# A change to a kernel

A Trainium2 kernel in raw Bass. Each change is traced through the code before it is run; then its result is given, and at the end why.

## The inputs

From the reference program:

~~~python
D_MODEL = 2048
BATCH = 1
SEQ = 256
DEPTH = 1
HEAD_DIM = 128
ROPE_THETA = 10000.0
NORM_EPS = 1e-6
Q_BLOCK = 128
NEG_INF = -1e30
TINY = 1e-30
NSA_HEADS = 8
NSA_KV_GROUPS = 2
NSA_HPG = NSA_HEADS // NSA_KV_GROUPS
CMP_BLOCK = 32
CMP_STRIDE = 16
CMP_HIDDEN = 256
SEL_BLOCK = 64
SEL_TOPK = 16
SEL_Q_CHUNK = 32
FORCED_SCORE = 1e4
WINDOW = 512
FOX_HEADS = 8
PEER_HEADS = 8
PEER_N_KEYS = 128
PEER_N_EXPERTS = PEER_N_KEYS * PEER_N_KEYS
PEER_KEY_DIM = 256
PEER_HALF = PEER_KEY_DIM // 2
PEER_TOPK = 16
PEER_TOKEN_CHUNK = 128
NSA_Q_W = NSA_HEADS * HEAD_DIM
NSA_KV_W = NSA_KV_GROUPS * HEAD_DIM
NSA_GATE_W = 3 * NSA_HEADS
FOX_W = FOX_HEADS * HEAD_DIM
IN_WIDTHS = (NSA_Q_W, NSA_KV_W, NSA_KV_W, NSA_KV_W, NSA_KV_W, NSA_KV_W, NSA_KV_W, NSA_GATE_W, FOX_W, FOX_W, FOX_W, FOX_HEADS, D_MODEL, D_MODEL)
IN_TOTAL = sum(IN_WIDTHS)
kernel_name = 'nsa_fox_peer_hybrid_block'
_drawn_inputs = setup_inputs
def setup_inputs(seed: int = 0) -> dict:
    key = jax.random.key(seed)
    ks = jax.random.split(key, 24)
    f32 = jnp.float32
    def nrm(k, shape, scale):
        return jax.random.normal(k, shape, f32) * scale
    return {
        'x': nrm(ks[0], (BATCH, SEQ, D_MODEL), 1.0),
        'norm_mix_gain': 1.0 + nrm(ks[1], (DEPTH, D_MODEL), 0.05),
        'w_in': nrm(ks[2], (DEPTH, D_MODEL, IN_TOTAL), D_MODEL ** -0.5),
        'nsa_gate_bias': nrm(ks[3], (DEPTH, NSA_GATE_W), 0.1),
        'fox_forget_bias': 3.0 + nrm(ks[4], (DEPTH, FOX_HEADS), 0.5),
        'merge_gate_bias': nrm(ks[5], (DEPTH, 2 * D_MODEL), 0.1),
        'k_cmp_pos': nrm(ks[6], (DEPTH, CMP_BLOCK, HEAD_DIM), 0.1),
        'k_cmp_w1': nrm(ks[7], (DEPTH, CMP_BLOCK * HEAD_DIM, CMP_HIDDEN), (CMP_BLOCK * HEAD_DIM) ** -0.5),
        'k_cmp_w2': nrm(ks[8], (DEPTH, CMP_HIDDEN, HEAD_DIM), CMP_HIDDEN ** -0.5),
        'v_cmp_pos': nrm(ks[9], (DEPTH, CMP_BLOCK, HEAD_DIM), 0.1),
        'v_cmp_w1': nrm(ks[10], (DEPTH, CMP_BLOCK * HEAD_DIM, CMP_HIDDEN), (CMP_BLOCK * HEAD_DIM) ** -0.5),
        'v_cmp_w2': nrm(ks[11], (DEPTH, CMP_HIDDEN, HEAD_DIM), CMP_HIDDEN ** -0.5),
        'w_up_nsa': nrm(ks[12], (DEPTH, NSA_Q_W, D_MODEL), NSA_Q_W ** -0.5),
        'w_up_fox': nrm(ks[13], (DEPTH, FOX_W, D_MODEL), FOX_W ** -0.5),
        'w_out': nrm(ks[14], (DEPTH, D_MODEL, D_MODEL), D_MODEL ** -0.5),
        'norm_ffn_gain': 1.0 + nrm(ks[15], (DEPTH, D_MODEL), 0.05),
        'peer_w_query': nrm(ks[16], (DEPTH, D_MODEL, PEER_HEADS * PEER_KEY_DIM), D_MODEL ** -0.5),
        'peer_sub_keys_1': nrm(ks[17], (DEPTH, PEER_HEADS, PEER_N_KEYS, PEER_HALF), PEER_HALF ** -0.5),
        'peer_sub_keys_2': nrm(ks[18], (DEPTH, PEER_HEADS, PEER_N_KEYS, PEER_HALF), PEER_HALF ** -0.5),
        'peer_expert_down': nrm(ks[19], (DEPTH, PEER_N_EXPERTS, D_MODEL), D_MODEL ** -0.5),
        'peer_expert_up': nrm(ks[20], (DEPTH, PEER_N_EXPERTS, D_MODEL), 0.5),
        'norm_final_gain': 1.0 + nrm(ks[21], (D_MODEL,), 0.05),
    }
def setup_inputs(seed=0):
    import zlib
    import numpy as np
    out = dict(_drawn_inputs(seed))
    spreads = {}
    factors = {'nsa_gate_bias': 2.92, 'k_cmp_pos': 4.273}
    for name, (base, spread) in spreads.items():
        noise = np.random.default_rng([zlib.crc32(name.encode()), seed]).standard_normal(out[name].shape)
        drawn = base * np.exp(spread * noise) if base else spread * noise
        out[name] = jnp.asarray(drawn.astype(out[name].dtype))
    for name, factor in factors.items():
        out[name] = (out[name] * factor).astype(out[name].dtype)
    return out
~~~

## The kernel

This version passes the check below. Parts that the changes do not touch are left out, as marked.

~~~python
from contextlib import ExitStack
import numpy as np
import concourse.bass as bass
from concourse import mybir
F32 = mybir.dt.float32
F32R = mybir.dt.float32r
U32 = mybir.dt.uint32
ALU = mybir.AluOpType
ACT = mybir.ActivationFunctionType
AX_X = mybir.AxisListType.X
P = 128
SEQ = 256
D = 2048
HALVES = SEQ // P
HD = 128
ROT = HD // 2
KC = D // P
NSA_H, GROUPS, HPG = 8, 2, 4
FOX_H = 8
CMP_STRIDE, CMP_BLOCK, CMP_HID = 16, 32, 256
NCMP = SEQ // CMP_STRIDE - CMP_BLOCK // CMP_STRIDE + 1
SCALE = float(HD) ** -0.5
# ... lines 23 to 25 left out
GELU_C0, GELU_C1 = 0.7978845608028654, 0.044715
PEER_H, NKEYS, TOPK = 8, 128, 16
SLOTS = PEER_H * TOPK
LOWEST = -3.0e38
# ... lines 30 to 32 left out
CT = {}
def _columns():
    at = 0
# ... lines 36 to 42 left out
def const_table():
    t = np.zeros((P, NCONST + NKEYS), np.float32)
    t[:, NCONST:] = np.arange(NKEYS)
    def put(name, a):
        lo, hi = CT[name]
# ... lines 48 to 57 left out
    end = np.arange(NCMP) * CMP_STRIDE + CMP_BLOCK - 1
# ... lines 59 to 71 left out
KPP = 4
GATES0, UPS0, OUT0, QRY0, NBLK = 11, 19, 23, 27, 31
# ... lines 74 to 76 left out
UNITS = [("fox", h) for h in range(FOX_H)] + [(b, h) for h in range(NSA_H) for b in ("sel", "win")]
NU = len(UNITS)
NSETUP, NLATE = 6, 6
# ... lines 80 to 88 stand in the diff
          k_cmp_w2, v_cmp_pos, v_cmp_w1, v_cmp_w2, w_up_nsa, w_up_fox, w_out, norm_ffn_gain, peer_w_query,
          peer_sub_keys_1, peer_sub_keys_2, peer_expert_down, peer_expert_up, norm_final_gain, consts, out):
    with ExitStack() as ctx:
        def sem(name):
            return ctx.enter_context(nc.semaphore(name))
        base = -(-nc.sbuf_base // 512) * 512
        def at(name, shape, kb, dt=F32):
            n = int(np.prod(shape[1:])) * 4
            assert base + kb * 1024 + n <= nc.sbuf_usable_end, name
            return nc.alloc_sbuf_tensor_at(name, shape, dt, offset=int(base + kb * 1024))
        ct = at("ct", [P, NCONST], 0)
        cols = at("cols", [P, P], 4.5)
        rows = at("rows", [64, 2, P], 5)
# ... lines 102 to 104 left out
        cut = [0]
# ... lines 106 to 114 left out
        def const(name, parts=P):
            lo, hi = CT[name]
            return ct[0:parts, lo:hi]
        ident = const("ident")
# ... lines 119 to 130 left out
        final_row = at("final_row", [P, D], 10)
# ... lines 132 to 136 left out
        xres = at("xres", [P, HALVES, D], 138)
# ... lines 138 to 143 left out
        xn = at("xn", [P, HALVES, D], 162)
# ... lines 145 to 156 left out
        down_rows = [at(f"down_rows{r}", [P, D], 42 + 8 * r if r < 4 else 8 * r - 22) for r in range(RING)]
# ... lines 158 to 161 left out
        val = at("val", [P, HALVES, PEER_H, 2, TOPK], 160)
        ind = at("ind", [P, HALVES, PEER_H, 2, TOPK], 198, U32)
        top = at("top", [P, HALVES, PEER_H, TOPK], 200)
        pos = at("pos", [P, HALVES, PEER_H, TOPK], 201, U32)
        gw = at("gw", [P, HALVES, PEER_H, TOPK], 202)
        eidx = at("eidx", [P, HALVES, SLOTS], 203, U32)
# ... lines 168 to 186 stand in the diff
        ss4 = tile(HALVES, 4)
        wsum = tile(2, PEER_H)
        rms = tile(3 * HALVES)
        rstd = tile(3 * HALVES)
        eps = tile(1)
# ... lines 192 to 217 left out
        psum = ctx.enter_context(nc.psum_tensor("psum", [P, 8, 512], F32))
# ... lines 219 to 227 left out
        act_seq = sem("act_seq")
# ... lines 229 to 236 left out
        squares = sem("squares")
# ... lines 238 to 275 left out
        lo_done = sem("lo_done")
        piece_used = sem("piece_used")
# ... lines 278 to 295 left out
        keyT_done = sem("keyT_done")
        ks_ps = sem("ks_ps")
        topk_read = sem("topk_read")
# ... lines 299 to 311 stand in the diff
        inner_done = sem("inner_done")
        tanh_done = sem("tanh_done")
        w_done = sem("w_done")
        w_ps = sem("w_ps")
        wT_done = sem("wT_done")
        dist_done = sem("dist_done")
        oh2_ready = sem("oh2_ready")
# ... lines 319 to 325 stand in the diff
        c_lo_done = sem("c_lo_done")
        half_summed = sem("half_summed")
        chunk_used = sem("chunk_used")
        row_loaded = sem("row_loaded")
        x2_done = sem("x2_done")
        y_done = sem("y_done")
# ... lines 332 to 340 left out
        def f32(a):
            return a.bitcast(F32)
# ... lines 343 to 347 left out
        SCORE_BANKS = ((2, 3, 6, 7), (4, 5, 6, 7))
# ... lines 349 to 354 left out
        def v_of(kind, h, kb):
            if kind == "fox":
                return vf[:, kb, h * HD:(h + 1) * HD]
            return kvsw[:, kb, ("sel", "win").index(kind), GROUPS + h // HPG, :]
        def head_slot(kind, h):
            return h if kind == "fox" else FOX_H + h
        def o_place(hs):
# ... lines 362 to 367 stand in the diff
            sp.dma_start(x_in[:, 0, :], x_v[:, 0, :]).then_inc(x_loaded[0], 16)
            sp.dma_start(x_in[:, 1, :], x_v[:, 1, :]).then_inc(x_loaded[1], 16)
            for dst, src in ((rows[0:32, 0, :], merge_gate_bias[0].rearrange("(c p) -> c p", p=P)),
                             (rows[32:48, 0, :], norm_mix_gain[0].rearrange("(c p) -> c p", p=P)),
                             (rows[48:64, 0, :], norm_ffn_gain[0].rearrange("(c p) -> c p", p=P)),
                             (rows[0:32, 1, :], k_cmp_pos[0]), (rows[32:64, 1, :], v_cmp_pos[0])):
                sp.dma_start(dst, src).then_inc(setup_loaded, 16)
            def load(b, src, first=False):
                for p in range(PIECES):
                    if not first:
                        sp.wait_ge(lo_done, 4 * (b - 1) + p + 1)
                    sp.dma_start(raw[:, p], src(p)).then_inc(raw_loaded[p], 16)
            def w_in_piece(col):
                return lambda p: w_in_v[:, KPP * p:KPP * p + KPP, col]
            for b in range(GATES0):
                col = W_IN_COL[b]
                if b == CMP_AFTER + 1:
                    for kv, w1 in enumerate((k_cmp_w1, v_cmp_w1)):
                        w1_v = w1[0].rearrange("(r d) h -> d r h", d=HD)
                        for p in range(PIECES):
                            if kv == 0:
                                sp.wait_ge(lo_done, 4 * (b - 1) + p + 1)
                            else:
                                sp.wait_ge(cmp_used, p + 1)
                            sp.dma_start(raw[:, p].rearrange("p k n -> p (k n)").rearrange("p (r h) -> p r h", h=CMP_HID),
                                         w1_v[:, 8 * p:8 * p + 8, :]).then_inc(raw_loaded[p], 16)
                    for p in range(PIECES):
                        sp.wait_ge(cmp_used, PIECES + p + 1)
                        sp.dma_start(raw[:, p], w_in_piece(slice(col, col + 512))(p)).then_inc(raw_loaded[p], 16)
# ... lines 397 to 400 left out
            for c in range(4):
                cs = slice(512 * c, 512 * c + 512)
                load(UPS0 + c, lambda p: (w_un_v if p < 2 else w_uf_v)[:, KPP * (p % 2):KPP * (p % 2) + KPP, cs])
            sp.wait_ge(o_hi_done, 16)
            sp.dma_start(xres[:], x_v).then_inc(xres_loaded, 16)
            for c in range(4):
                cs = slice(512 * c, 512 * c + 512)
                load(OUT0 + c, lambda p: w_out_v[:, KPP * p:KPP * p + KPP, cs])
            for c in range(4):
                cs = slice(512 * c, 512 * c + 512)
# ... lines 411 to 423 stand in the diff
                    sp.wait_ge(y_done, 2 * half + q + 1)
                    sp.dma_start(out_v[:, half, cs], xn[:, half, cs]).then_inc(stored, 16)
            sp.wait_ge(stored, 2 * 16 * HALVES)
        @block.tensor
        def _(pe):
            def mm(*a, **k):
                return nc.tensor.matmul(*a, skip_group_check=True, **k)
            pe.wait_ge(setup_loaded, 16 * NSETUP)
            nc.tensor.transpose(psum[:, 7, 0:64], rows[:, 0, :], ident[0:64, 0:64])
            nc.tensor.transpose(psum[:, 7, 64:128], rows[:, 1, :], ident[0:64, 0:64]).then_inc(cols_ps, 1)
# ... lines 434 to 443 left out
            def nat_piece(hi, lo, p, banks, n=512, kpp=KPP, w0=0):
                for k in range(kpp):
                    kk = kpp * p + k
                    for half in range(HALVES):
# ... lines 448 to 451 left out
                        last = mm(o, act_lo[:, kk, t], hi[:, k, :], start=False, stop=kk == KC - 1)
                return last
            def tr_piece(hi, lo, ahi, alo, k0, bank, nk):
                for k in range(KPP):
                    kk = k0 + k
                    for c in range(4):
                        o = psum[:, bank + c // 2, (c % 2) * SEQ:(c % 2 + 1) * SEQ]
                        cs = slice(c * P, (c + 1) * P)
                        first = kk == 0 and c % 2 == 0
# ... lines 461 to 684 left out
            def key_scores(half, pair):
                for j in range(4 * pair, 4 * pair + 4):
                    last = mm(psum[:, SCORE_BANKS[half][pair], (j % 4) * NKEYS:(j % 4 + 1) * NKEYS],
                              qT[:, j, half * P:(half + 1) * P], keysT[:, j, :], start=True, stop=True)
                return last
            def scores_behind(c):
                def behind(p):
                    if p == 0:
                        pe.wait_ge(actA, QRY0 + c - 8)
                        pe.wait_ge(dveA, QRY0 + c - 8)
                        key_scores(0, c - 1).then_inc(ks_ps, 1)
# ... lines 696 to 702 left out
            pe.wait_ge(actA, NBLK - 8)
            pe.wait_ge(dveA, NBLK - 8)
            key_scores(0, 3).then_inc(ks_ps, 1)
            pe.wait_ge(topk_read, 4)
            for pair in range(4):
                last = key_scores(1, pair)
            last.then_inc(ks_ps, 1)
            def numbers_T(half):
                pe.wait_ge(num_done, half + 1)
                if half > 0:
                    pe.wait_ge(numT_done, half)
                for l in range(2):
                    ins = nc.tensor.transpose(psum[:, 0, l * P:(l + 1) * P], key12[:, l, :], ident)
                ins.then_inc(num_ps, 1)
            def weights_T(half):
# ... lines 718 to 736 stand in the diff
                for q in range(2):
                    spread(i * 2 + q, 0, q)
            weights_T(1)
            with pe.Fori(NB // 2, NB) as i:
                for q in range(2):
# ... lines 742 to 766 stand in the diff
            def seq(ins):
                ins.then_inc(pool_seq, 1)
                n[0] += 1
            def rope(x1, x2, cos, sin, t1, t2, done, count):
                tt = nc.gpsimd.tensor_tensor
                seq(tt(t1, x1, sin, ALU.mult))
# ... lines 773 to 779 left out
                tt(x2, x2, t1, ALU.add).then_inc(done, 1)
                pool.wait_ge(done, count)
            def table(name, heads):
# ... lines 783 to 794 left out
            def ctable(name):
                return const(name, NCMP).unsqueeze(1).to_broadcast([NCMP, GROUPS, ROT])
            pool.wait_ge(kc_done, 1)
            rope(kc[:, :, 0:ROT], kc[:, :, ROT:HD], ctable("cosc"), ctable("sinc"), crt[:, 0], crt[:, 1], kcr_done, 1)
            pool.wait_ge(abT_done, 1)
            pool.wait_ge(cmp_used, 8)
# ... lines 801 to 833 stand in the diff
            n = [0]
            def seq(ins):
                ins.then_inc(act_seq, 1)
                n[0] += 1
# ... lines 838 to 840 left out
            def norm_stats(src, junk, i, half):
                seq(A(junk[:, half, :], src[:, half, :], ACT.Square, accum_out=ss[:, i:i + 1]))
                act.wait_ge(act_seq, n[0])
                A(rms[:, i:i + 1], ss[:, i:i + 1], ACT.Sqrt, bias=eps[:, 0:1], scale=1.0 / D).then_inc(squares, 1)
            def split_x(n0, gain, q):
                for k in range(4 * q, 4 * q + 4):
                    act.wait_ge(xT_ps, n0 + k + 1)
                    A(act_hi[:, k, :], psum[:, X_BANKS[n0 > 0][k % 4], 0:SEQ], ACT.Copy,
                      scale=cols[:, gain + k:gain + k + 1]).then_inc(act_hi_done, 1)
# ... lines 850 to 853 left out
            def ld(dst, src):
                act.dma_start(dst, src).then_inc(late_loaded, 16)
# ... lines 856 to 1022 left out
            def part_squares(c):
                act.wait_ge(dveA, OUT0 + c - 7)
                for half in range(HALVES):
                    ins = A(xn[:, half, 512 * c:512 * c + 512], xres[:, half, 512 * c:512 * c + 512], ACT.Square,
                            accum_out=ss4[:, half, c:c + 1])
# ... lines 1028 to 1033 left out
            for f in range(4):
                act.wait_ge(keyT_ps, f + 1)
                nc.scalar.copy(keysT[:, 4 * f:4 * f + 4, :].rearrange("p j k -> p (j k)"), psum[:, 6 + f % 2, :]).then_inc(keyT_done, 1)
            part_squares(3)
            act.wait_ge(ms_done, 1)
            A(rms[:, HALVES:2 * HALVES], ss[:, HALVES:2 * HALVES], ACT.Sqrt, bias=eps[:, 0:1],
              scale=1.0 / D).then_inc(squares, 1)
# ... lines 1041 to 1054 left out
                hi_piece(b, 3)
            evac(NBLK - 1)
            def soft_exp_of(i, half, h0, h1):
# ... lines 1058 to 1065 stand in the diff
                    soft_exp_of(k + 1, half, h, h + 2)
            def numbers_out(half):
                act.wait_ge(num_ps, half + 1)
# ... lines 1069 to 1089 stand in the diff
                nc.scalar.copy(W[:, 1 - half, :, bass.ds(t0, BT)].rearrange("p i t -> p t i"),
                               psum[:, 2 + par, :].rearrange("p (t i) -> p t i", i=NKEYS)).then_inc(W_out, 1)
            soft_pairs(range(0, 4))
            numbers_out(0)
            soft_pairs(range(4, 6))
            gelu_tanh_of(0)
# ... lines 1096 to 1101 stand in the diff
                for q in range(2):
                    spread_out(i * 2 + q, 0, q, i * (2 * BT) + BT * q)
# ... lines 1104 to 1120 stand in the diff
                one_hots(NB + q, 1, q, BT * q)
            with act.Fori(NB // 2, NB - 1) as i:
                for q in range(2):
                    spread_out(i * 2 + q, 1, q, i * (2 * BT) + (BT * q - P))
                    one_hots(i * 2 + (q + 2), 1, q, i * (2 * BT) + (BT * (q + 2) - P))
# ... lines 1126 to 1138 stand in the diff
        @block.vector
        def _(dve):
            V = nc.vector
            tt, ts, stt = V.tensor_tensor, V.tensor_scalar, V.scalar_tensor_tensor
            n = [0]
            def seq(ins):
                ins.then_inc(dve_seq, 1)
                n[0] += 1
            def settle():
                dve.wait_ge(dve_seq, n[0])
# ... lines 1149 to 1151 left out
            V.memset(eps, EPS).then_inc(const_done, 1)
            def inverse_rms(i0, count):
                dve.wait_ge(squares, count)
                seq(V.reciprocal(rstd[:, i0:i0 + HALVES], rms[:, i0:i0 + HALVES]))
                settle()
            def scale_rows(dst, src, i0, q):
                cs = slice(512 * q, 512 * q + 512)
# ... lines 1159 to 1161 left out
            def lo_x(n0, gain, q):
                for k in range(4 * q, 4 * q + 4):
                    dve.wait_ge(act_hi_done, n0 + k + 1)
                    stt(act_lo[:, k, :], psum[:, X_BANKS[n0 > 0][k % 4], 0:SEQ], cols[:, gain + k:gain + k + 1],
                        f32(act_hi[:, k, :]), ALU.mult, ALU.subtract).then_inc(act_lo_done, 1)
# ... lines 1167 to 1414 left out
            def topk_end(half, h0, h1):
# ... lines 1416 to 1430 left out
                oh = onehot[:, hs].rearrange("p h s c -> p (h s) c")
# ... lines 1432 to 1442 left out
                V.tensor_copy(eidx[:, half, ks], eidf[:, ks]).then_inc(eidx_done, 1)
                if h1 == PEER_H:
                    V.sem_inc(num_done, 1)
            def topk_weights(count, half, h0, h1):
                hs = slice(h0, h1)
# ... lines 1448 to 1458 left out
            V.tensor_reduce(ss[:, HALVES:2 * HALVES], ss4[:], AX_X, ALU.add).then_inc(ms_done, 1)
# ... lines 1460 to 1463 left out
            scale_rows(xn, xres, HALVES, 2)
            lo_piece(QRY0, 1)
            lo_x(KC, FFN_G, 1)
            scale_rows(xn, xres, HALVES, 3)
            def with_gain(half):
# ... lines 1469 to 1479 stand in the diff
            lo_piece(QRY0, 3)
            with_gain(0)
            for c in (1, 2):
# ... lines 1483 to 1494 left out
                dve.wait_ge(ks_ps, c)
                top_lists(0, 2 * c - 2)
                lo_piece(b, 3)
                top_lists(0, 2 * c - 1)
# ... lines 1499 to 1563 stand in the diff
                else:
                    k, part = ((G - 2) // 3 + 2, (G - 2) % 3) if G < 8 else ((G - 8) // 3 + 4, (G - 8) % 3)
                half, h = k // 4, 2 * (k % 4)
                if part == 0:
                    dve.wait_ge(ks_ps, 4 if half == 0 else 5)
                    top_lists(half, h)
                    top_lists(half, h + 1)
                elif part == 1:
                    top_sums(half, h)
                    top_sums(half, h + 1)
# ... lines 1574 to 1616 stand in the diff
        'norm_final_gain']
def kernel(**inputs):
# ... lines 1619 to 1626 left out
    table = const_table()
# ... lines 1628 to 1633 left out
~~~

## The check

Each version is built for the chip and then run in the instruction-level simulator with its race detector on. The run must end, and the outputs must be finite and agree with the reference within bounds. A version can fail by a data race, a semaphore race, a deadlock, NaN or inf, wrong values, a read of memory that it has not written, or a refusal by the build. The simulator fills memory that was never written with NaN and refuses most reads of bytes that still belong to an earlier tile.

## Change 1, to the kernel above

~~~diff
--- before.py
+++ after.py
@@ -80,9 +80,15 @@
 P_RING = 4
 GS = 8
 GPH = SLOTS // GS
-NG = HALVES * GPH
-GPP = 2 * TOPK // GS
 RING = 8
+LATE_H = 5
+DENSE = (SLOTS, LATE_H * TOPK)
+LATE = SLOTS - DENSE[1]
+NG = (DENSE[0] + DENSE[1]) // GS
+SPREAD_G = 20
+LATE_C0 = 18
+LATE_RING = 4
+LATE_A = 32
 BT = 4
 NB = P // BT
 def build(nc, x, norm_mix_gain, w_in, nsa_gate_bias, fox_forget_bias, merge_gate_bias, k_cmp_pos, k_cmp_w1,
@@ -168,19 +174,21 @@
         pab = at("pab", [P, 2, PEER_H, TOPK], 204, U32)
         pabf = at("pabf", [P, 2, PEER_H, TOPK], 205)
         indf = at("indf", [P, PEER_H, 2, TOPK], 206)
-        acc = at("acc", [P, GS], 207)
-        idx_stage = at("idx_stage", [P, 2, GS], 207.25, U32)
         numT = at("numT", [P, HALVES, 2, P], 0.5)
         dots = at("dots", [P, HALVES, SLOTS], 2.5)
         iota128 = at("iota128", [P, NKEYS], 3.5)
         wT = at("wT", [P, P], 4.5)
         W = at("W", [P, HALVES, NKEYS, P], 10)
-        oh = [at("oh0", [P, 2, 2, BT, NKEYS], 178), at("oh1", [P, 2, 2, BT, NKEYS], 170)]
-        u_raw = at("u_raw", [P, 2, D], 154)
+        oh = at("oh", [P, 2, 2, BT, NKEYS], 186)
+        U_AT = (154, 162, 194, 138)
+        u_raw = [at(f"u_raw{r}", [P, D], kb) for r, kb in enumerate(U_AT)]
+        u_lo = [at(f"u_lo{r}", [P, D], kb, F32R) for r, kb in enumerate(U_AT)]
         u_hi = at("u_hi", [P, 2, D], 178, F32R)
-        u_lo = [at("u_lo0", [P, D], 194, F32R), at("u_lo1", [P, D], 170, F32R)]
         c_hi = at("c_hi", [P, 2, HALVES, P], 204, F32R)
-        c_lo = [at("c_lo0", [P, HALVES, P], 206, F32R), at("c_lo1", [P, HALVES, P], 203, F32R)]
+        c_lo = [at("c_lo0", [P, HALVES, P], 206, F32R), at("c_lo1", [P, HALVES, P], 5, F32R)]
+        late_rows = [at(f"late_rows{r}", [P, D], kb) for r, kb in enumerate((10, 74, 18, 82))]
+        LATE_FREE = (16, 16, 32, 32)
+        late_g = at("late_g", [P, 2, LATE], 0.5)
         key12 = at("key12", [P, 2, SLOTS], 5)
         eidf = at("eidf", [P, SLOTS], 6)
         ss = tile(3 * HALVES)
@@ -299,13 +307,13 @@
         soft_in = sem("soft_in")
         soft_exp = sem("soft_exp")
         eidx_done = sem("eidx_done")
-        idx_copied = sem("idx_copied")
-        turn = sem("turn")
+        xres_in = sem("xres_in")
+        late_in = [sem(f"late_in{r}") for r in range(LATE_RING)]
+        late_used = sem("late_used")
         down_in = [sem(f"down_in{r}") for r in range(RING)]
         down_used = sem("down_used")
         gelu_in = sem("gelu_in")
         gelu_tanh = sem("gelu_tanh")
-        acc_out = sem("acc_out")
         num_done = sem("num_done")
         num_ps = sem("num_ps")
         numT_done = sem("numT_done")
@@ -319,7 +327,7 @@
         oh_ready = sem("oh_ready")
         W_ps = sem("W_ps")
         W_out = sem("W_out")
-        u_loaded = [sem(f"u_loaded{r}") for r in range(2)]
+        u_loaded = [sem(f"u_loaded{r}") for r in range(4)]
         u_hi_done = sem("u_hi_done")
         u_lo_done = sem("u_lo_done")
         c_hi_done = sem("c_hi_done")
@@ -362,6 +370,14 @@
             return NSA_H + hs if hs < FOX_H else hs - FOX_H
         def last_unit(hs):
             return hs if hs < FOX_H else FOX_H + 2 * (hs - FOX_H) + 1
+        def late_slot(j):
+            return j % 2 if j < 16 else j % LATE_RING
+        def late_turn(j):
+            return sum(late_slot(k) == late_slot(j) for k in range(j + 1))
+        def late_before(j):
+            return max(k for k in range(j) if late_slot(k) == late_slot(j))
+        def late_first(r):
+            return min(k for k in range(2 * LATE) if late_slot(k) == r)
         block = ctx.enter_context(nc.Block())
         @block.sync
         def _(sp):
@@ -411,13 +427,15 @@
                 load(QRY0 + c, lambda p: w_q_v[:, KPP * p:KPP * p + KPP, cs])
             up_v = peer_expert_up[0].rearrange("(c p) d -> p c d", p=P)
             sp.wait_ge(eidx_done, 8)
-            sp.wait_ge(down_used, SLOTS)
-            for q in range(2):
-                sp.dma_start(u_raw[:, q, :], up_v[:, q, :]).then_inc(u_loaded[q], 16)
-            with sp.Fori(1, NKEYS // 2) as i:
-                for q in range(2):
-                    sp.wait_ge(u_lo_done, i * 2 + (q - 1))
-                    sp.dma_start(u_raw[:, q, :], up_v[:, bass.ds(i * 2 + q, 1), :].rearrange("p o d -> p (o d)")).then_inc(u_loaded[q], 16)
+            for i in range(NKEYS):
+                if i == 1:
+                    sp.wait_ge(down_used, SLOTS)
+                if i == 3:
+                    sp.wait_ge(xres_in, 1)
+                if i >= 4:
+                    sp.wait_ge(chunk_used, i - 3)
+                sp.dma_start(u_raw[i % 4][:], up_v[:, i, :]).then_inc(u_loaded[i % 4], 16)
+            sp.wait_ge(late_used, 2 * LATE)
             sp.dma_start(final_row[:], norm_final_gain.unsqueeze(0).partition_broadcast(P)).then_inc(row_loaded, 16)
             for half in range(HALVES):
                 for q, cs in enumerate(OUT_COLS):
@@ -718,19 +736,24 @@
                 pe.wait_ge(w_done, half + 1)
                 if half > 0:
                     pe.wait_ge(wT_done, half)
-                nc.tensor.transpose(psum[:, 1, 0:P], gw[:, half].rearrange("p h s -> p (h s)"), ident).then_inc(w_ps, 1)
+                n = DENSE[half]
+                nc.tensor.transpose(psum[0:n, 1, 0:P], gw[:, half].rearrange("p h s -> p (h s)")[:, 0:n], ident).then_inc(w_ps, 1)
             def spread(b, half, par, first=False):
                 pe.wait_ge(oh_ready, b + 1)
                 pe.wait_ge(oh2_ready, b + 1)
                 if not first:
                     pe.wait_ge(W_out, b - 1)
                 for q in range(BT):
-                    ins = mm(psum[:, 2 + par, q * P:(q + 1) * P], oh[half][:, 0, par, q, :], oh[half][:, 1, par, q, :],
-                             start=True, stop=True)
+                    ins = mm(psum[:, 2 + par, q * P:(q + 1) * P], oh[0:DENSE[half], 0, par, q, :],
+                             oh[0:DENSE[half], 1, par, q, :], start=True, stop=True)
                 ins.then_inc(W_ps, 1)
             numbers_T(0)
             weights_T(0)
             numbers_T(1)
+            pe.wait_ge(topk_read, 5)
+            for c in range(4):
+                last = mm(psum[:, 4 + c, :], ident, xres[:, 0, 512 * c:512 * c + 512], start=True, stop=False)
+            last.then_inc(xres_in, 1)
             spread(0, 0, 0, first=True)
             spread(1, 0, 1, first=True)
             with pe.Fori(1, NB // 2) as i:
@@ -742,25 +765,24 @@
                     spread(i * 2 + q, 1, q)
             pe.wait_ge(W_out, 2 * NB)
             pe.wait_ge(wT_done, 2)
-            pe.wait_ge(topk_read, 5)
             def up_chunk(i, q, first=False, end=False):
                 pe.wait_ge(u_lo_done, i + 1)
                 pe.wait_ge(c_lo_done, i + 1)
                 for half in range(HALVES):
-                    hi, lo = c_hi[:, q, 1 - half, :], c_lo[q][:, 1 - half, :]
+                    hi, lo = c_hi[:, q % 2, 1 - half, :], c_lo[q % 2][:, 1 - half, :]
                     for c in range(4):
-                        o, n = psum[:, 4 * half + c, :], slice(512 * c, 512 * c + 512)
-                        mm(o, hi, u_hi[:, q, n], start=first, stop=False)
+                        o, n = psum[:, 4 * (1 - half) + c, :], slice(512 * c, 512 * c + 512)
+                        mm(o, hi, u_hi[:, q % 2, n], start=first and half == 1, stop=False)
                         mm(o, hi, u_lo[q][:, n], start=False, stop=False)
-                        last = mm(o, lo, u_hi[:, q, n], start=False, stop=end)
+                        last = mm(o, lo, u_hi[:, q % 2, n], start=False, stop=end)
                     last.then_inc(half_summed if half == 0 else chunk_used, 1)
-            up_chunk(0, 0, first=True)
-            up_chunk(1, 1)
-            with pe.Fori(1, NKEYS // 2 - 1) as i:
-                for q in range(2):
-                    up_chunk(i * 2 + q, q)
-            up_chunk(NKEYS - 2, 0)
-            up_chunk(NKEYS - 1, 1, end=True)
+            for q in range(4):
+                up_chunk(q, q, first=q == 0)
+            with pe.Fori(1, NKEYS // 4 - 1) as i:
+                for q in range(4):
+                    up_chunk(i * 4 + q, q)
+            for q in range(4):
+                up_chunk(NKEYS - 4 + q, q, end=q == 3)
         @block.gpsimd
         def _(pool):
             n = [0]
@@ -801,33 +823,29 @@
             asel = const("augsel", 2 * FOX_H)
             for h in range(FOX_H):
                 nc.gpsimd.tensor_scalar(aug[:, h, :], abT[:, 0, :], asel[:, h:h + 1], None, ALU.mult).then_inc(aug_done, 1)
-            places = eidx[:].rearrange("p h s -> p (h s)")
-            def gather_group(G, par, first=False):
-                for s in range(GS):
-                    if not first:
-                        pool.wait_ge(down_used, G * GS + (s - RING + 1))
-                        pool.sem_inc(turn, 1)
-                    elif s < 4:
-                        pool.wait_ge(lo_done, 4 * (NBLK - 1) + s + 1)
-                    else:
-                        pool.wait_ge(piece_used, 4 * NBLK)
-                    if s == 0:
-                        nc.gpsimd.tensor_copy(idx_stage[:, par], places[:, 0:GS] if first else
-                                              places[:, bass.ds(G * GS, GS)]).then_inc(idx_copied, 1)
-                        pool.wait_ge(idx_copied, G + 1)
-                        if not first:
-                            pool.sem_inc(turn, 1)
-                    nc.gpsimd.indirect_dma_start(
-                        down_rows[s][:], None, peer_expert_down[0],
-                        bass.IndirectOffsetOnAxis(ap=idx_stage[:, par, s:s + 1], axis=0)).then_inc(down_in[s], 16)
-            for pair in range(HALVES * PEER_H // 2):
-                pool.wait_ge(eidx_done, pair + 1)
-                if pair == 0:
-                    gather_group(0, 0, first=True)
-                    gather_group(1, 1)
-                with pool.Fori(max(GPP * pair // 2, 1), GPP * (pair + 1) // 2) as i:
-                    for q in range(2):
-                        gather_group(i * 2 + q, q)
+            def gather(rows, table, half, slot, landed):
+                nc.gpsimd.indirect_dma_start(rows[:], None, table, bass.IndirectOffsetOnAxis(
+                    ap=eidx[:, half, slot:slot + 1], axis=0)).then_inc(landed, 16)
+            for t in range(NG * GS):
+                half, slot = t // SLOTS, t % SLOTS
+                if slot % (2 * TOPK) == 0:
+                    pool.wait_ge(eidx_done, t // (2 * TOPK) + 1)
+                if t >= RING:
+                    pool.wait_ge(down_used, t - RING + 1)
+                elif t < 4:
+                    pool.wait_ge(lo_done, 4 * (NBLK - 1) + t + 1)
+                else:
+                    pool.wait_ge(piece_used, 4 * NBLK)
+                gather(down_rows[t % RING], peer_expert_down[0], half, slot, down_in[t % RING])
+            pool.wait_ge(eidx_done, HALVES * PEER_H // 2)
+            for j in range(2 * LATE):
+                r = late_slot(j)
+                if j == late_first(r):
+                    pool.wait_ge(c_lo_done, LATE_FREE[r])
+                else:
+                    pool.wait_ge(late_used, late_before(j) + 1)
+                gather(late_rows[r], (peer_expert_down if j < LATE else peer_expert_up)[0], 1, DENSE[1] + j % LATE,
+                       late_in[r])
         @block.scalar
         def _(act):
             A = nc.scalar.activation
@@ -1058,8 +1076,16 @@
                 act.wait_ge(soft_in, i)
                 A(gw[:, half, h0:h1], gw[:, half, h0:h1], ACT.Exp).then_inc(soft_exp, 1)
             def final_stats(half):
-                act.wait_ge(x2_done, half + 1)
-                norm_stats(xres, xn, 2 * HALVES + half, half)
+                i = 2 * HALVES + half
+                if half == 0:
+                    act.wait_ge(half_summed, NKEYS)
+                    src = psum[:, 4:8, :].rearrange("p k n -> p (k n)")
+                else:
+                    act.wait_ge(x2_done, 1)
+                    src = xres[:, 1, :]
+                seq(A(xn[:, half, :], src, ACT.Square, accum_out=ss[:, i:i + 1]))
+                act.wait_ge(act_seq, n[0])
+                A(rms[:, i:i + 1], ss[:, i:i + 1], ACT.Sqrt, bias=eps[:, 0:1], scale=1.0 / D).then_inc(squares, 1)
             def soft_pairs(pairs):
                 for k in pairs:
                     half, h = k // 4, 2 * (k % 4)
@@ -1069,21 +1095,26 @@
                 nc.scalar.copy(numT[:, half].rearrange("p l t -> p (l t)"), psum[:, 0, 0:2 * P]).then_inc(numT_done, 1)
             def gelu_tanh_of(half):
                 act.wait_ge(inner_done, half + 1)
-                A(pabf[:, 1], pabf[:, 0], ACT.Tanh, scale=GELU_C0).then_inc(tanh_done, 1)
+                hs = slice(0, DENSE[half] // TOPK)
+                A(pabf[:, 1, hs], pabf[:, 0, hs], ACT.Tanh, scale=GELU_C0).then_inc(tanh_done, 1)
+            def late_tanh(turn, lo, hi):
+                act.wait_ge(inner_done, HALVES + turn)
+                A(late_g[:, 1, lo:hi], late_g[:, 0, lo:hi], ACT.Tanh, scale=GELU_C0).then_inc(tanh_done, 1)
             def weights_out(half):
                 act.wait_ge(w_ps, half + 1)
-                nc.scalar.copy(wT[:], psum[:, 1, 0:P]).then_inc(wT_done, 1)
+                nc.scalar.copy(wT[0:DENSE[half]], psum[0:DENSE[half], 1, 0:P]).then_inc(wT_done, 1)
             def one_hots(b, half, par, t0, first=False):
                 if not first:
                     act.wait_ge(W_ps, b - 1)
                 qs = range(BT - ACT_TOKENS[half], BT)
+                k = DENSE[half]
                 for q in qs:
-                    A(oh[half][:, 0, par, q, :], iota128[:], ACT.Abs, bias=numT[:, half, 1, bass.ds(t0 + q, 1)],
+                    A(oh[0:k, 0, par, q, :], iota128[0:k], ACT.Abs, bias=numT[0:k, half, 1, bass.ds(t0 + q, 1)],
                       scale=-1.0).then_inc(dist_done, 1)
                 for q in qs:
                     before = b * ACT_TOKENS[0] if half == 0 else b * ACT_TOKENS[1] + NB * (ACT_TOKENS[0] - ACT_TOKENS[1])
                     act.wait_ge(dist_done, before + (q - qs[0] + 1))
-                    ins = A(oh[half][:, 0, par, q, :], oh[half][:, 0, par, q, :], ACT.Relu, bias=1.0, scale=-1.0)
+                    ins = A(oh[0:k, 0, par, q, :], oh[0:k, 0, par, q, :], ACT.Relu, bias=1.0, scale=-1.0)
                 ins.then_inc(oh2_ready, 1)
             def spread_out(b, half, par, t0):
                 act.wait_ge(W_ps, b + 1)
@@ -1096,6 +1127,15 @@
             weights_out(0)
             soft_pairs(range(6, 8))
             numbers_out(1)
+            def u_high(i):
+                act.wait_ge(u_loaded[i % 4], 16 * (i // 4 + 1))
+                if i == 1:
+                    act.wait_ge(W_ps, 2 * NB)
+                if i >= 2:
+                    act.wait_ge(chunk_used, i - 1)
+                nc.scalar.copy(u_hi[:, i % 2, :], u_raw[i % 4][:]).then_inc(u_hi_done, 1)
+            act.wait_ge(ks_ps, 5)
+            u_high(0)
             for q in range(2):
                 one_hots(q, 0, q, BT * q, first=True)
             with act.Fori(0, NB // 2 - 1) as i:
@@ -1104,17 +1144,10 @@
                     one_hots(i * 2 + (q + 2), 0, q, i * (2 * BT) + BT * (q + 2))
             for q in range(2):
                 spread_out(NB - 2 + q, 0, q, P - 2 * BT + BT * q)
-            def u_high(i, q, turn_, first=False):
-                act.wait_ge(u_loaded[q], turn_ * 16)
-                if not first:
+            def c_high(i):
+                if i >= 2:
                     act.wait_ge(chunk_used, i - 1)
-                nc.scalar.copy(u_hi[:, q, :], u_raw[:, q, :]).then_inc(u_hi_done, 1)
-            def c_high(i, q):
-                w = W[:, :, bass.ds(i, 1), :].rearrange("p h o t -> p h (o t)")
-                nc.scalar.copy(c_hi[:, q], w).then_inc(c_hi_done, 1)
-            act.wait_ge(ks_ps, 5)
-            u_high(0, 0, 1, first=True)
-            u_high(1, 1, 1, first=True)
+                nc.scalar.copy(c_hi[:, i % 2], W[:, :, i, :]).then_inc(c_hi_done, 1)
             gelu_tanh_of(1)
             weights_out(1)
             for q in range(2):
@@ -1126,13 +1159,16 @@
             for q in range(2):
                 spread_out(2 * NB - 2 + q, 1, q, P - 2 * BT + BT * q)
             act.wait_ge(W_out, 2 * NB)
-            c_high(0, 0)
-            c_high(1, 1)
-            with act.Fori(1, NKEYS // 2) as i:
-                for q in range(2):
-                    act.wait_ge(chunk_used, i * 2 + (q - 1))
-                    c_high(i * 2 + q, q)
-                    u_high(i * 2 + q, q, i + 1)
+            c_high(0)
+            u_high(1)
+            c_high(1)
+            for i in range(2, NKEYS):
+                c_high(i)
+                u_high(i)
+                if i == LATE_C0 + LATE_A + 1:
+                    late_tanh(1, 0, LATE_A)
+                if i == LATE_C0 + LATE + 1:
+                    late_tanh(2, LATE_A, LATE)
             sqrt_table()
             for half in range(HALVES):
                 final_stats(half)
@@ -1469,11 +1505,13 @@
                 dve.wait_ge(fin_loaded, 32)
                 dve.wait_ge(xT_ps, 2 * KC)
                 seq(tt(xn[:, half, :], xn[:, half, :], ffn_row[:], ALU.mult))
-            def dot(G, half, s):
+            def row_dot(rows, half, slot):
+                return V.tensor_tensor_reduce(out=rows[:], in0=rows[:], in1=xn[:, half, :], scale=1.0, scalar=0.0,
+                                              op0=ALU.mult, op1=ALU.add, accum_out=dots[:, half, slot:slot + 1])
+            def dot(G, s):
+                t = G * GS + s
                 dve.wait_ge(down_in[s], G * 16 + 16)
-                V.tensor_tensor_reduce(out=down_rows[s][:], in0=down_rows[s][:],
-                                       in1=xn[:, half, :], scale=1.0, scalar=0.0, op0=ALU.mult, op1=ALU.add,
-                                       accum_out=acc[:, s:s + 1]).then_inc(down_used, 1)
+                row_dot(down_rows[s], t // SLOTS, t % SLOTS).then_inc(down_used, 1)
             lo_x(KC, FFN_G, 2)
             lo_piece(QRY0, 2)
             lo_x(KC, FFN_G, 3)
@@ -1499,65 +1537,79 @@
             lo_piece(NBLK - 1, 0)
             evac(NBLK - 2)
             lo_piece(NBLK - 1, 1)
-            dot(0, 0, 0)
+            dot(0, 0)
             lo_piece(NBLK - 1, 2)
-            dot(0, 0, 1)
+            dot(0, 1)
             lo_piece(NBLK - 1, 3)
-            dot(0, 0, 2)
-            dot(0, 0, 3)
+            dot(0, 2)
+            dot(0, 3)
             evac(NBLK - 1)
             topk_weights(1, 0, 0, 2)
-            all_dots = dots[:].rearrange("p h s -> p (h s)")
-            def group(G, half, begun=0):
-                if begun == 0:
-                    dve.wait_ge(acc_out, G)
-                for s in range(begun, GS):
-                    dot(G, half, s)
-                dve.wait_ge(down_used, G * GS + GS)
-                V.tensor_copy(all_dots[:, bass.ds(G * GS, GS)], acc[:]).then_inc(acc_out, 1)
+            def gelu_inner(half, lo, hi, g1, g2):
+                a = dots[:, half, lo:hi]
+                seq(tt(g1, a, a, ALU.mult))
+                settle()
+                seq(ts(g2, g1, GELU_C1, 1.0, ALU.mult, ALU.add))
+                settle()
+                tt(g1, g2, a, ALU.mult).then_inc(inner_done, 1)
+            def gelu_outer(turn, half, lo, hi, g1, g2, done):
+                a = dots[:, half, lo:hi]
+                g = gw[:, half].rearrange("p h s -> p (h s)")[:, lo:hi]
+                dve.wait_ge(tanh_done, turn)
+                seq(stt(g1, g2, 1.0, a, ALU.add, ALU.mult))
+                settle()
+                stt(g, g1, 0.5, g, ALU.mult, ALU.mult).then_inc(done, 1)
             def weights(half):
-                dve.wait_ge(acc_out, GPH * (half + 1))
-                a = dots[:, half, :].rearrange("p (h s) -> p h s", s=TOPK)
-                g1, g2 = pabf[:, 0], pabf[:, 1]
-                seq(tt(g1, a, a, ALU.mult))
-                settle()
-                seq(ts(g2, g1, GELU_C1, 1.0, ALU.mult, ALU.add))
-                settle()
-                tt(g1, g2, a, ALU.mult).then_inc(inner_done, 1)
-                dve.wait_ge(tanh_done, half + 1)
-                seq(stt(g1, g2, 1.0, a, ALU.add, ALU.mult))
-                settle()
-                stt(gw[:, half], g1, 0.5, gw[:, half], ALU.mult, ALU.mult).then_inc(w_done, 1)
+                dve.wait_ge(down_used, SLOTS * half + DENSE[half])
+                g1, g2 = (pabf[:, l].rearrange("p h s -> p (h s)")[:, 0:DENSE[half]] for l in range(2))
+                gelu_inner(half, 0, DENSE[half], g1, g2)
+                gelu_outer(half + 1, half, 0, DENSE[half], g1, g2, w_done)
             def one_hots(b, half, par, t0, first=False):
                 mine = BT - ACT_TOKENS[half]
                 if not first:
                     dve.wait_ge(W_ps, b - 1)
+                k = DENSE[half]
                 if mine:
-                    n2 = numT[:, half, 1, bass.ds(t0, mine)].unsqueeze(2).to_broadcast([P, mine, NKEYS])
-                    tt(oh[half][:, 0, par, 0:mine], iota128[:].unsqueeze(1).to_broadcast([P, mine, NKEYS]), n2, ALU.is_equal)
+                    n2 = numT[0:k, half, 1, bass.ds(t0, mine)].unsqueeze(2).to_broadcast([k, mine, NKEYS])
+                    tt(oh[0:k, 0, par, 0:mine], iota128[0:k].unsqueeze(1).to_broadcast([k, mine, NKEYS]), n2, ALU.is_equal)
                 for q in range(BT):
-                    ins = ts(oh[half][:, 1, par, q, :], iota128[:], numT[:, half, 0, bass.ds(t0 + q, 1)],
-                             wT[:, bass.ds(t0 + q, 1)], ALU.is_equal, ALU.mult)
+                    ins = ts(oh[0:k, 1, par, q, :], iota128[0:k], numT[0:k, half, 0, bass.ds(t0 + q, 1)],
+                             wT[0:k, bass.ds(t0 + q, 1)], ALU.is_equal, ALU.mult)
                 ins.then_inc(oh_ready, 1)
-            def u_low(i, q):
+            def u_low(i):
                 dve.wait_ge(u_hi_done, i + 1)
-                tt(u_lo[q][:], u_raw[:, q, :], f32(u_hi[:, q, :]), ALU.subtract).then_inc(u_lo_done, 1)
-            def c_low(i, q):
+                tt(u_lo[i % 4][:], u_raw[i % 4][:], f32(u_hi[:, i % 2, :]), ALU.subtract).then_inc(u_lo_done, 1)
+            def c_low(i):
                 dve.wait_ge(c_hi_done, i + 1)
-                w = W[:, :, bass.ds(i, 1), :].rearrange("p h o t -> p h (o t)")
-                tt(c_lo[q][:], w, f32(c_hi[:, q]), ALU.subtract).then_inc(c_lo_done, 1)
-            def residual(half):
-                dve.wait_ge(half_summed if half == 0 else chunk_used, NKEYS)
-                tt(xres[:, half, :], psum[:, 4 * half:4 * half + 4, :].rearrange("p k n -> p (k n)"),
-                   xres[:, half, :], ALU.add).then_inc(x2_done, 1)
+                tt(c_lo[i % 2][:], W[:, :, i, :], f32(c_hi[:, i % 2]), ALU.subtract).then_inc(c_lo_done, 1)
+            def late_dot(j):
+                r = late_slot(j)
+                dve.wait_ge(late_in[r], 16 * late_turn(j))
+                row_dot(late_rows[r], 1, DENSE[1] + j).then_inc(late_used, 1)
+            def late_add(j):
+                r, slot = late_slot(j), DENSE[1] + j - LATE
+                w = gw[:, 1].rearrange("p h s -> p (h s)")[:, slot:slot + 1]
+                dve.wait_ge(late_in[r], 16 * late_turn(j))
+                dve.wait_ge(late_used, j)
+                stt(xres[:, 1, :], late_rows[r][:], w, xres[:, 1, :], ALU.mult, ALU.add).then_inc(late_used, 1)
+            def late_inner(lo, hi):
+                dve.wait_ge(late_used, hi)
+                gelu_inner(1, DENSE[1] + lo, DENSE[1] + hi, late_g[:, 0, lo:hi], late_g[:, 1, lo:hi])
+            def late_weights(turn, lo, hi):
+                gelu_outer(HALVES + turn, 1, DENSE[1] + lo, DENSE[1] + hi, late_g[:, 0, lo:hi], late_g[:, 1, lo:hi], w_done)
+                dve.wait_ge(w_done, HALVES + turn)
+            def residual():
+                dve.wait_ge(chunk_used, NKEYS)
+                tt(xres[:, 1, :], psum[:, 0:4, :].rearrange("p k n -> p (k n)"), xres[:, 1, :], ALU.add).then_inc(x2_done, 1)
             def final(half):
                 dve.wait_ge(squares, 3 + half)
                 i = 2 * HALVES + half
                 seq(V.reciprocal(rstd[:, i:i + 1], rms[:, i:i + 1]))
                 settle()
                 dve.wait_ge(row_loaded, 16)
+                x2 = psum[:, 4:8, :].rearrange("p k n -> p (k n)") if half == 0 else xres[:, 1, :]
                 for cs in OUT_COLS:
-                    stt(xn[:, half, cs], xres[:, half, cs], rstd[:, i:i + 1], final_row[:, cs], ALU.mult, ALU.mult).then_inc(y_done, 1)
+                    stt(xn[:, half, cs], x2[:, cs], rstd[:, i:i + 1], final_row[:, cs], ALU.mult, ALU.mult).then_inc(y_done, 1)
             def between(G):
                 if G < 2:
                     k, part = 1, G + 1
@@ -1574,43 +1626,50 @@
                 else:
                     topk_end(half, h, h + 2)
                     topk_weights(k + 1, half, h, h + 2)
-            for G in range(20):
-                group(G, G // GPH, begun=4 if G == 0 else 0)
-                if G == GPH - 1:
+            for G in range(NG):
+                if G == SPREAD_G:
+                    dve.wait_ge(numT_done, 2)
+                    dve.wait_ge(wT_done, 1)
+                for q in range(4 if G == 0 else 0, GS):
+                    dot(G, q)
+                    if G >= SPREAD_G:
+                        t, n_ = GS * (G - SPREAD_G) + q, GS * (NG - SPREAD_G)
+                        for b in range(NB * t // n_, NB * (t + 1) // n_):
+                            one_hots(b, 0, b % 2, BT * b, first=b < 2)
+                if G == SLOTS // GS - 1:
                     between(G)
                     weights(0)
-                else:
+                elif G < SPREAD_G:
                     between(G)
-            dve.wait_ge(numT_done, 2)
-            dve.wait_ge(wT_done, 1)
-            group(20, 1)
-            for q in range(4):
-                one_hots(q, 0, q % 2, BT * q, first=q < 2)
-            with dve.Fori(21, 28) as i:
-                group(i, 1)
-                for q in range(4):
-                    one_hots(i * 4 + (q - 80), 0, q % 2, i * (4 * BT) + (BT * q - 20 * 4 * BT))
-            with dve.Fori(28, NG - 1) as i:
-                group(i, 1)
-            u_low(0, 0)
-            group(NG - 1, 1)
+                if G == NG - 2:
+                    u_low(0)
             weights(1)
             dve.wait_ge(wT_done, 2)
             with dve.Fori(NB // 2, NB) as i:
                 for q in range(2):
                     one_hots(i * 2 + q, 1, q, i * (2 * BT) + (BT * q - P))
             dve.wait_ge(W_ps, 2 * NB)
-            c_low(0, 0)
-            u_low(1, 1)
-            c_low(1, 1)
-            with dve.Fori(1, NKEYS // 2) as i:
-                for q in range(2):
-                    c_low(i * 2 + q, q)
-                    u_low(i * 2 + q, q)
-            for half in range(HALVES):
-                residual(half)
-            for half in range(HALVES):
-                final(half)
+            c_low(0)
+            for i in range(1, NKEYS):
+                c_low(i)
+                u_low(i)
+                j = i - LATE_C0
+                if 0 <= j < LATE:
+                    late_dot(j)
+                elif LATE <= j < 2 * LATE:
+                    late_add(j)
+                if j == LATE_A:
+                    late_inner(0, LATE_A)
+                if j == LATE_A + 3:
+                    late_weights(1, 0, LATE_A)
+                if j == LATE:
+                    late_inner(LATE_A, LATE)
+                if j == LATE + 3:
+                    late_weights(2, LATE_A, LATE)
+            dve.wait_ge(late_used, 2 * LATE)
+            final(0)
+            residual()
+            final(1)
 _INS = ['x', 'norm_mix_gain', 'w_in', 'nsa_gate_bias', 'fox_forget_bias', 'merge_gate_bias', 'k_cmp_pos', 'k_cmp_w1',
         'k_cmp_w2', 'v_cmp_pos', 'v_cmp_w1', 'v_cmp_w2', 'w_up_nsa', 'w_up_fox', 'w_out', 'norm_ffn_gain',
         'peer_w_query', 'peer_sub_keys_1', 'peer_sub_keys_2', 'peer_expert_down', 'peer_expert_up',
~~~

### Trace

1. The diff in order.
 - Constants: DENSE=(128,80), LATE=48, NG=208/8=26, ring sizes.
 - SBUF: `acc` and `idx_stage` go. One `oh` at 186 KB; four `u_raw`/`u_lo` in place at 154, 162, 194, 138; `c_lo1` at 5; `late_rows` at 10, 74, 18, 82; `late_g` at 0.5.
 - Semaphores: `xres_in`, `late_in`, `late_used` and four `u_loaded` arrive; `idx_copied`, `turn`, `acc_out` go.
 - SP: unrolled loads of the up table.
 - PE: 80-row transposes and spreads; `xres` half 0 goes into banks 4-7; half 1 sums in banks 0-3.
 - Pool: unrolled gathers, then 96 late ones.
 - ACT: `u_high(0)` moves early; late tanh.
 - DVE: dots go straight to `dots`; late dots and adds; a reordered tail.

2. Placement. `W` is 2·128·128·4 = 128 KiB, at 10 to 138. `xres` half 0 is 138 to 146 and half 1 is 146 to 154. `xn` halves are 162 and 170. `u_hi` is 178 to 194, so `u_hi[1]` shares 186 to 194 with `oh`. The slot at 194 ends at 202, exactly where `gw` begins, and `eidx` at 203 stays live because `c_lo1` has left 203. `late_g` is 384 bytes inside `numT` half 0.

3. Does load i=1 (162) destroy `xn` half 0 early? `sp.wait_ge(down_used, SLOTS)` means all 128 half-0 dots are finished. Late dots read half 1 only, which nothing new overlaps.

4. Does load i=2 (194 to 202) land on live top-k data? It covers `ind`, `top` and `pos`. Its gate is `eidx_done` 8, from `topk_end` of pair 7 at G=19, with `down_used` 128 already met. `topk_weights` follows on DVE. If it read `top`, nothing would order that against the DMA. Its body is left out. The printed part shows ACT taking `exp` of `gw` in place, and `gw` lies outside the slot. No printed line reads `top` after `eidx_done` 8; this stays an open risk, not a finding.

5. Does load i=3 (138) destroy `xres` half 0? `xres_in` follows four fp32 matmuls of `ident` with `xres[:, 0]` into banks 4-7. `ident` ends at 0.5 KB if it is the first 128 columns; `weights_T` uses it at the same stage anyway. PE waits `topk_read` 5 first, the wait that formerly guarded these banks. The scores of half 1 and the earlier evacuations precede that. No printed matmul touches banks 4-7 until `up_chunk`: numbers use 0, weights 1, spreads 2 and 3.

6. Are accumulation bits right? `start=True` on the `xres` matmul sets every column's bit in banks 4-7. `up_chunk` loop half 0 writes `4 * (1 - half) + c` = banks 4-7 with start false, so it adds. Loop half 1 starts banks 0-3 on chunk 0's first matmul only, after `W_out` 64 and `wT_done` 2. The Trainium skill states that a matmul without the first flag adds where the bit is set. `c_hi[..., 1 - half]` matches `W[:, 1 - half]`, so tokens and banks agree.

7. The up ring. Load i=4 waits `chunk_used` 1, so chunk 0 has left slot 0; load 127 waits 124, so chunk 123 has left slot 3. `u_high(i)` waits `u_loaded[i % 4]` at 16·(i//4+1) and `chunk_used` i-1, freeing `u_hi[i % 2]`. `u_low` overwrites its raw row after `u_hi_done`, element for element. `u_high(1)` waits `W_ps` 64, so no spread still reads `oh` at 186.

8. Early `u_high(0)`: can it block its own cause? It needs load 0, which needs only `eidx_done` 8. PE needs `numbers_T(1)` and `topk_read` 5, both reached by G=19. DVE reaches `u_low(0)` at G=24, after that load. There is no cycle.

9. Spreads. For G=20 to 25, t runs 0 to 47 and b covers 0 to 31 (t=47 gives 31). Half 1 begins at b=32 and waits `W_ps` 31, so spread 30, the last user of parity 0, has finished; sharing one `oh` is therefore covered. Half 1 works on 80 partitions throughout: transpose output, `wT`, one-hots and contraction. Stale partitions 80 to 127 are not read.

10. Dense gathers. t=192 is half 1, slot 64, waiting `eidx_done` 7, which covers heads 4 and 5. Buffer reuse waits `down_used` t-7. `dot` waits `G * 16 + 16`. `weights(1)` waits `down_used` 128+80=208, the final count, so it reads finished `dots`.

11. Late ring. Slots alternate 0,1 for j<16, then j%4; first uses are 0, 1, 18, 19. Rows 0 and 1 lie over chunks 0-15 of the two halves of `W`, freed at `c_lo_done` 16; rows 2 and 3 over chunks 16-31, freed at 32. `c_low` itself waits on `c_hi_done`, so both readers have finished. j=16 waits for j=14's use (`late_used` 15). DVE reaches dot 18 at i=36, after `c_lo_done` 32. Slot turns multiply by 16 with a single gather outstanding per slot.

12. Late weights. At j=32 `late_used` 32 covers dots 0-31. ACT's tanh is at i=51, DVE's wait for `tanh_done` 3 at i=53; the second pair is i=66, 67 and 69. `inner_done` gives 3 and 4, as waited. ACT at i=51 needs chunk 49, which DVE supplied before i=50. Add j=48 uses slot 80, weighted at j=35; add j=80 uses slot 112, weighted at j=51. Each add waits `late_used` j, so the `xres` chain is ordered. `late_g` writes follow `W_ps` 64, hence all `numT` half-0 readers.

13. Tail. ACT reads banks 4-7 after `half_summed` 128 while PE writes 0-3: different banks. Its junk output at 162 covers slot 1, last used by chunk 125, finished earlier in PE order. `final(0)` reads those banks after `squares` 3. The first-norm calls are left out, but the new `final_stats` increments exactly as `norm_stats` did, so the count at this point is unaltered. DVE issues `final(0)` before `residual()`, and `final_stats(0)` needs only PE. `final_row` at 10 is loaded after `late_used` 96, so row slot 0 is free.

14. Operands. Pool touches no PSUM; `final` and `final_stats` take one PSUM input; fp32 `ident` and `xres` agree in dtype. The semaphore total rises by five; the full count cannot be formed.

15. Weighing. No printed line gives a fault. The riskiest new access is the load into 194 to 202, held by `sp.wait_ge(eidx_done, 8)`, with a residue in the unseen `topk_weights`. The `xres` overwrite is closed by `xres_in` and the late rows by `LATE_FREE`. The forecast is a pass.

Verdict before the run: it passes the check (chance of passing: 77 in 100).

### Result

The version passed the check. It also gave the right result on a Trainium2 chip.

## Why change 1 passed

A near version deadlocked:

~~~text
DeadlockException: Deadlock detected!
simulate(): machine quiescent with 17 timeline(s) still parked — deadlock:
  core 0 I-10279: parked on SemWait { wait: SyncWait { sync_type: semaphore, id: 221, ant_name: Some("u_hi_done"), wait_mode: sem_ge_imm, wait_value: Some(1), wait_reg: None }, receive_overhead_ns: 7 }
  core 0 I-11305: parked on SemWait { wait: SyncWait { sync_type: semaphore, id: 215, ant_name: Some("W_ps"), wait_mode: sem_ge_reg, wait_value: None, wait_reg: Some("Activation_tmp_7503") }, receive_overhead_ns: 4 }
[cut]
~~~

From that version to this one:

~~~diff
--- before.py
+++ after.py
@@ -1128,4 +1128,13 @@
             soft_pairs(range(6, 8))
             numbers_out(1)
+            def u_high(i):
+                act.wait_ge(u_loaded[i % 4], 16 * (i // 4 + 1))
+                if i == 1:
+                    act.wait_ge(W_ps, 2 * NB)
+                if i >= 2:
+                    act.wait_ge(chunk_used, i - 1)
+                nc.scalar.copy(u_hi[:, i % 2, :], u_raw[i % 4][:]).then_inc(u_hi_done, 1)
+            act.wait_ge(ks_ps, 5)
+            u_high(0)
             for q in range(2):
                 one_hots(q, 0, q, BT * q, first=True)
@@ -1136,17 +1145,8 @@
             for q in range(2):
                 spread_out(NB - 2 + q, 0, q, P - 2 * BT + BT * q)
-            def u_high(i):
-                act.wait_ge(u_loaded[i % 4], 16 * (i // 4 + 1))
-                if i == 1:
-                    act.wait_ge(W_ps, 2 * NB)
-                if i >= 2:
-                    act.wait_ge(chunk_used, i - 1)
-                nc.scalar.copy(u_hi[:, i % 2, :], u_raw[i % 4][:]).then_inc(u_hi_done, 1)
             def c_high(i):
                 if i >= 2:
                     act.wait_ge(chunk_used, i - 1)
                 nc.scalar.copy(c_hi[:, i % 2], W[:, :, i, :]).then_inc(c_hi_done, 1)
-            act.wait_ge(ks_ps, 5)
-            u_high(0)
             gelu_tanh_of(1)
             weights_out(1)
~~~

The weak place is DVE's `u_low(0)`, placed by `if G == NG - 2`, at G=24. By then the one-hot formula (G=20 to 25, t up to 39 of 48) has issued batches 0 to 25. Batches 26 to 31 come at G=25, behind `dve.wait_ge(u_hi_done, i + 1)` on the same in-order queue.

ACT must therefore raise `u_hi_done` without needing batch 26. In the passing version `u_high(0)` stands before `one_hots(q, 0, q, BT * q, first=True)` and the half-0 `Fori`. It needs only load 0, gated by `sp.wait_ge(eidx_done, 8)`, and `ks_ps` 5. Its target `u_hi[:, 0]` at 178 to 186 KB ends where `oh` begins.

The near version had `u_high(0)` after that loop. DVE waits `u_hi_done` 1, as the message prints; ACT's `spread_out` waits `W_ps` in a register (`Activation_tmp_7503`), likely for 27; PE's spread 26 waits `oh_ready` 27; and that comes only from DVE after `u_low(0)`. The cycle follows from the code, and the moved lines are the whole difference. In the kernel before the change, `u_low(0, 0)` came after every half-0 one-hot, so a late `u_high` was harmless.

The trace in hindsight. The forecast was right. Step 8 decided it, but only in part: it asked "can it block its own cause?" and checked load 0, PE and the G=24 wait. It never set `u_low(0)` against the six half-0 batches still unissued, nor named ACT's spread loop, which is the reason the early place is necessary. Step 9 had the batch range yet did not join it to step 8.

Steps 4 and 13 rested on left-out lines (`topk_weights`, the first-norm counts), and step 5 on an `if` about `ident`. The clean run settles that the load into 194 to 202 KB raised no race in the simulator; the right result on the chip agrees for that run. It does not show why `squares` 3 suffices.

To carry over. When a wait is placed in the middle of an unrolled loop on one engine, count which of that engine's later increments are still unissued there, and check that the engine expected to satisfy the wait does not first sit in a loop that needs them.
